# A change to a kernel

A Trainium2 kernel in Tile. Each change is traced through the code before it is run; then its result is given, and at the end why.

## The inputs

From the reference program:

~~~python
D_MODEL = 2048
BATCH = 1
SEQ = 256
DEPTH = 1
DEC_BATCH = 8
DEC_SEQ = 8
PAST_LEN = 2048
PAGE_SIZE = 128
GLA_HEADS = 4
GLA_DK = D_MODEL // 2 // GLA_HEADS
GLA_DV = D_MODEL // GLA_HEADS
GLA_GATE_RANK = 16
GLA_GATE_TAU = 16.0
GLA_CHUNK = 64
SSD_INNER = 2 * D_MODEL
SSD_HEAD_DIM = 64
SSD_HEADS = SSD_INNER // SSD_HEAD_DIM
SSD_GROUPS = 8
SSD_HPG = SSD_HEADS // SSD_GROUPS
SSD_STATE = 128
SSD_CONV = 4
SSD_CONV_DIM = SSD_INNER + 2 * SSD_GROUPS * SSD_STATE
SSD_CHUNK = 64
D_FF = ((8 * D_MODEL // 3 + 255) // 256) * 256
N_ADA = 6
EPS = 1e-6
SPLIT_SIZES = (GLA_HEADS * GLA_DK, GLA_HEADS * GLA_DK, GLA_HEADS * GLA_DV, GLA_HEADS * GLA_DV,
               GLA_GATE_RANK, SSD_INNER, SSD_CONV_DIM, SSD_HEADS, 2 * D_MODEL)
N_IN = sum(SPLIT_SIZES)
kernel_name = "hybrid_gla_ssd_adaln_decoder_step"
_first_inputs = setup_inputs
_narrow_inputs = setup_inputs
~~~

The reference program's inputs, by name, type and shape:

~~~text
x_prompt: float32 [1, 256, 2048]
x_sample: float32 [8, 8, 2048]
c_prompt: float32 [1, 2048]
c_sample: float32 [8, 2048]
state_gla: float32 [1, 8, 4, 256, 512]
state_ssm: float32 [1, 8, 64, 64, 128]
state_conv: float32 [1, 8, 3, 6144]
w_ada: float32 [1, 2048, 12288]
b_ada: float32 [1, 12288]
w_in: float32 [1, 2048, 20560]
w_gla_gate: float32 [1, 16, 1024]
b_gla_gate: float32 [1, 1024]
gla_norm: float32 [1, 512]
w_gla_proj: float32 [1, 2048, 2048]
conv_w: float32 [1, 4, 6144]
conv_b: float32 [1, 6144]
dt_bias: float32 [1, 64]
A_log: float32 [1, 64]
d_skip: float32 [1, 64]
ssd_norm: float32 [1, 4096]
w_ssd_proj: float32 [1, 4096, 2048]
w_mix_out: float32 [1, 2048, 2048]
w_ffn_in: float32 [1, 2048, 11264]
w_ffn_out: float32 [1, 5632, 2048]
final_norm: float32 [2048]
~~~

## The kernel

This version passes the check below. Parts that the changes do not touch are left out, as marked.

~~~python
from contextlib import ExitStack
import numpy as np
import concourse.bass as bass
import concourse.bacc as bacc
import concourse.tile as tile
from concourse import mybir
from concourse.bass_utils import run_bass_kernel_spmd
F32 = mybir.dt.float32
F32R = mybir.dt.float32r
I32 = mybir.dt.int32
AF = mybir.ActivationFunctionType
ALU = mybir.AluOpType
PSUM = bass.MemoryType.PSUM
DRAM = bass.MemoryType.DRAM
D = 2048
NT = 320
NP = 256
NS = 64
KT = 16
EPS = 1e-6
GH = 4
NG = 8
FFC = (8, 8, 6)
ADA_ORDER = [1, 5, 2, 6, 3, 7] + list(range(8, 24))
NQ = 21
N_S = 10
N_ST = 10
N_N = 5
GATE_Q = 1
FLUSH = 2
SPARE = (8, 16)
AHEAD0 = 4
AHEAD = 4
NORM_SLOTS = (2, 5)
S_AHEAD = 2
GLA_ORDER = ("i5", "i7", "p0", "i6", "i8", "p1", "i10", "i9", "p2", "i11")
C_MASK = 0
C_SEL = 448
C_ROW = 512
C_N = 516
E_ONES = 0
E_IDENT = 128
E_BA = 256
E_N = 352
V_GN = 0
V_SN = 4
V_FN = 36
V_DS = 52
V_CB = 84
V_CW = 132
V_N = 324
def hybrid_kernel(tc, ctx, a, o):
    nc = tc.nc
    V, S, G = nc.vector, nc.scalar, nc.gpsimd
    const = ctx.enter_context(tc.tile_pool(name="const", bufs=1))
    stage = ctx.enter_context(tc.tile_pool(name="stage", bufs=2))
    pool = ctx.enter_context(tc.tile_pool(name="pool", bufs=1))
    psum = ctx.enter_context(tc.tile_pool(name="psum", bufs=1, space=PSUM))
    dram = ctx.enter_context(tc.tile_pool(name="dram", bufs=1, space=DRAM))
    ctx.enter_context(tc.manual_schedule(engines={mybir.EngineType.PE}))
    def qtile(dt=F32, name="q"):
        t = pool.tile([128, 4, NT], dt, tag="q", bufs=NQ, name=name)
        return t
    def stile(shape, dt=F32, name="s"):
        t = pool.tile(shape, dt, tag="s", bufs=N_S, name=name)
        return t
    def ntile(shape, dt=F32, name="n"):
        t = pool.tile(shape, dt, tag="n", bufs=N_N, name=name)
        return t
    def mm_ps():
        t = psum.tile([128, 512], F32, tag="mm", bufs=4, name="mm")
        return t
    def ax_ps(name="ax"):
        t = psum.tile([128, 512], F32, tag="ax", bufs=3, name=name)
        return t
    erl = const.tile([128, E_N], F32)
    cst = const.tile([128, C_N], F32)
    vec = const.tile([128, V_N], F32)
# ... lines 79 to 82 left out
    eps_t = const.tile([128, 1], F32)
    one_t = const.tile([128, 1], F32)
    mod = const.tile([128, 96, 9], F32)
    V.memset(eps_t, EPS)
    V.memset(one_t, 1.0)
    def tt(eng, out, in0, in1, op):
        return eng.tensor_tensor(out=out, in0=in0, in1=in1, op=op)
    def act(out, in_, func, **kw):
        return S.activation(out=out, in_=in_, func=func, **kw)
    class Tensor:
        last = None
        def matmul(self, *args, **kw):
            Tensor.last = nc.tensor.matmul(*args, **kw)
        def transpose(self, *args, **kw):
            Tensor.last = nc.tensor.transpose(*args, **kw)
    T = Tensor()
    def now(x):
        if Tensor.last is not None:
            after(x, Tensor.last)
        return x
    def after(x, y):
        tc.add_manual_dep(x.ins, y.ins.name, mybir.DependencyInfo(mybir.DependencyClass.NoSync, mybir.DependencyReason.DATA),
                          reason="take the buffer no earlier than its data")
    def split(hi, lo, src, eng=V):
        first = S.copy(hi, src)
        return first, tt(eng, lo, src, hi.bitcast(F32), ALU.subtract)
    class Background:
        def __init__(self):
            self.queue = []
            self.wait = 0
        def add(self, gen):
            self.queue.append(gen)
        def tick(self):
            if self.wait > 0:
                self.wait -= 1
                return
            if self.queue:
                try:
                    self.wait = next(self.queue[0]) or 0
                except StopIteration:
                    self.queue.pop(0)
        def drain(self):
            while self.queue:
                self.wait = 0
                self.tick()
    bg = Background()
    def load_raw(src, spare=False):
        if spare:
            raw = pool.tile([128, 1024], F32, tag="q", bufs=NQ, name="araw")
        else:
            raw = stage.tile([128, 1024], F32, tag="raw", bufs=4, name="raw")
        load = nc.sync.dma_start(raw, src)
        if spare:
            now(load)
        return raw
    def split_w(raw):
        whi = stage.tile([128, 1024], F32R, tag="whi", bufs=3, name="whi")
        wlo = stage.tile([128, 1024], F32R, tag="wlo", bufs=3, name="wlo")
        return (whi, wlo), split(whi, wlo, raw)
    class Stream:
        def __init__(self, plan):
            self.plan = plan
            self.raws = []
            self.parts = []
            self.used = 0
            self.hold = []
        def fetch(self, n):
            while len(self.raws) < min(self.used + n, len(self.plan)):
                name, i, q, h = self.plan[len(self.raws)]
                self.raws.append(load_raw(a[name][i, q, :, h * 1024:(h + 1) * 1024]))
        def ahead(self, n):
            self.fetch(n)
            while len(self.parts) < min(self.used + n, len(self.plan)):
                i = len(self.parts)
                part, ops = split_w(self.raws[i])
                self.parts.append(part)
                hold = self.hold.pop(0) if self.hold else None
                for x, y in zip(ops, hold or ()):
                    after(x, y)
        def take(self, name):
            assert self.plan[self.used] == name, (self.plan[self.used], name)
            self.ahead(1)
            self.used += 1
            return self.parts[self.used - 1]
    STAGES = ((0, (0,)), (0, (1,)), (1, (0, 1)), (2, (0, 1)), (3, (0, 1)))
    COLS = (1, 2, 4, 3, 0)
    def win(i):
        return [("w_in", i, q) for q in range(4)]
    def plan():
        p = []
        for w in GLA_ORDER:
            p += win(int(w[1:])) if w[0] == "i" else [("w_gp", int(w[1:]), n) for n in range(4)]
        for g in range(NG):
            base = 12 + 5 * (g // 2)
            if g % 2 == 0:
                p += win(base)
            p += win(base + 1 + 2 * (g % 2))
            p += win(base + 2 + 2 * (g % 2))
            p += [("w_gp", 3, n) for n in range(4)] if g == 0 else [("w_sp", g - 1, n) for n in range(4)]
        for c in range(4):
            p += win(32 + c)
            if c == 0:
                p += [("w_sp", NG - 1, n) for n in range(4)]
            p += win(36 + c)
        p += [("w_mix", n, q) for n in range(4) for q in range(4)]
        c0 = 0
        for nch in FFC:
            p += [("w_fi", c0 + c, q) for c in range(nch) for q in range(4)]
            p += [("w_fo", n, c0 // 2 + q) for n in range(4) for q in range(nch // 2)]
            c0 += nch
        return [("w_in", ci, q, h) for q, halves in STAGES for ci in COLS for h in halves] + [
            w + (h,) for w in p for h in range(2)]
    stream = Stream(plan())
    c_s = const.tile([128, KT, 32], F32)
    V.memset(c_s, 0.0)
    c_raw = stile([128, KT, 9], name="c_raw")
    nc.sync.dma_start(c_raw, a["cT"])
    act(c_s[:, :, 0:9], c_raw, AF.Silu)
    class Ada:
        def __init__(self):
            self.units = []
            for h in range(2):
                for c in (0, 4):
                    self.units += [(a["w_adf"][c // 4, h, u], c, 2 * h, 2, u) for u in range(2)]
            for j, c in enumerate(ADA_ORDER):
                self.units += [(a["w_ada"][j, q], c, 0, 4, q) for q in range(4)]
            self.loaded = []
            self.parts = []
            self.ps = None
            self.hold = None
        def load(self, small=False, spare=False):
            if self.units:
                src, c, b0, nb, q = self.units.pop(0)
                if small:
                    raws = []
                    for h in range(4):
                        raw = stile([128, 512], name="araw")
                        now(nc.sync.dma_start(raw, src[:, h * 512:(h + 1) * 512]))
                        raws.append(raw)
                else:
                    raws = [load_raw(src[:, h * 1024:(h + 1) * 1024], spare or c < 8) for h in range(2)]
                self.loaded.append((c, b0, nb, q, raws))
        def mm(self):
            self.flush()
            if not self.loaded:
                return
            c, b0, nb, q, raws = self.loaded.pop(0)
            if q == 0:
                t = psum.tile([128, 512], F32, tag="ad", bufs=1, name="ad")
# ... lines 232 to 235 left out
            for j in range(m):
                T.matmul(self.ps[32 * (j % 4):32 * (j % 4) + 32, :w], c_s[:, m * q + j, :],
                         raws[j // n][:, (j % n) * w:(j % n) * w + w], start=q == 0 and j < 4,
                         stop=q == nb - 1 and j >= m - 4, tile_position=(0, 32 * (j % 4)))
            if q == nb - 1:
                part = stile([128, 512], name="adap")
                S.copy(part[:, :w], self.ps[:, :w])
                self.parts.append((c, b0, nb, part))
        def flush(self):
            while self.parts:
# ... lines 246 to 252 left out
                src = pool.tile([128, nb, 9], F32, tag="ada", bufs=1, name="strips")
                V.tensor_reduce(out=src, in_=p2[:, 0:128 * nb].rearrange("p (a j m) -> p a m j", j=4, m=32)[:, :, 0:9],
                                axis=mybir.AxisListType.X, op=ALU.add)
                if c // 4 in (1, 4):
                    x = V.scalar_tensor_tensor(out=dst, in0=src, scalar=1.0, in1=bias, op0=ALU.add, op1=ALU.add)
                else:
                    x = tt(V, dst, src, bias, ALU.add)
                if self.hold:
                    after(x, self.hold)
                    self.hold = None
                if c // 4 == 2:
                    V.tensor_scalar(out=dst, in0=dst, scalar1=0.5, scalar2=None, op0=ALU.mult)
        def busy(self):
            return bool(self.units or self.loaded)
    ada = Ada()
    def block(ps, wh, wl, xh, xl, start, stop):
        T.matmul(ps, wh, xh, start=start, stop=False)
        T.matmul(ps, wh, xl, start=False, stop=False)
        T.matmul(ps, wl, xh, start=False, stop=stop)
    def quad_mm(pss, name, xq, first, last, evac, n_ada, apart, later):
# ... lines 273 to 275 left out
        for h in range(2):
            wh, wl = stream.take(name + (h,))
            for mb in range(4):
                for k2 in range(2):
                    kk = 2 * h + k2
                    c = k2 * 512 + mb * 128
                    block(pss[mb][:, :NT], wh[:, c:c + 128], wl[:, c:c + 128],
                          xh[:, kk], xl[:, kk], first and kk == 0, last and kk == 3)
                if mb == 0:
                    stream.ahead(1 if apart and last and h == 1 else S_AHEAD)
                if h == 0 and mb == 1 and later is not None:
                    later()
                if last and h == 1 and evac is not None:
                    evac(mb, pss)
                bg.tick()
        if n_ada:
            ada.mm()
    quad_no = [0]
    ada_every = [0]
    def gemm(names, quads, evac, apart=False):
        pss = [mm_ps() for _ in range(4)]
        n = len(names)
        for q in range(n):
            quad_no[0] += 1
            xq = quads(q) if callable(quads) else quads[q]
            quad_mm(pss, names[q], xq, q == 0, q == n - 1, evac,
                    1 if ada_every[0] and len(ada.units) > 4 and quad_no[0] % ada_every[0] == 0 else 0, apart,
                    (lambda: quads(q + 1)) if callable(quads) and q + 1 < n else None)
    def rstd_from(accs, n):
        ps = ax_ps("sum")
        for i, acc in enumerate(accs):
            T.matmul(ps[:, :NT], ones, acc, start=i == 0, stop=i == len(accs) - 1)
        r = ntile([128, NT], name="rstd")
        act(r, ps[:, :NT], AF.Sqrt, scale=1.0 / n, bias=eps_t)
        V.reciprocal(r, r)
        return r
    TOK = ((0, 0), (128, 0), (192, 64))
    def rstd_sums(ps, accs):
        for tb, (t0, _) in enumerate(TOK):
            for i, acc in enumerate(accs):
                T.matmul(ps[:, tb:tb + 1], acc[:, t0:t0 + 128], ones[:, 0:1], start=i == 0, stop=i == len(accs) - 1)
    def rstd_rows(ps, n):
        v = const.tile([128, 3], F32, name="v")
        act(v, ps[:, 0:3], AF.Sqrt, scale=1.0 / n, bias=eps_t)
        V.reciprocal(v, v)
        for tb, (t0, skip) in enumerate(TOK):
            T.matmul(ps[:, 64 + t0 + skip:192 + t0], v[:, tb:tb + 1].to_broadcast([128, 128]), ident[:, skip:],
                     start=True, stop=True)
        return ps[:, 64:64 + NT]
    def sqrt_table(x):
        after(S.preload_act_table_set("sqrt_and_others"), x)
    def sq_acc(acc, src, first, eng):
        if first:
            act(acc, src, AF.Square)
        else:
            s = ntile([128, NT], name="sq")
            act(s, src, AF.Square)
            tt(eng, acc, acc, s, ALU.add)
    def bc_seq(blk):
        return mod[:, blk, 1:9].unsqueeze(2).to_broadcast([128, 8, 8])
    def seqs(t):
        return t[:, NP:NT].rearrange("p (b t) -> p b t", t=8)
    def modulate(f, hi, lo, k, b_sc, b_sh):
        act(f[:, :NP], f[:, :NP], AF.Identity, scale=mod[:, b_sc + k, 0:1], bias=mod[:, b_sh + k, 0:1])
        fs = seqs(f)
        tt(V, fs, fs, bc_seq(b_sc + k), ALU.mult)
        tt(V, fs, fs, bc_seq(b_sh + k), ALU.add)
        return split(hi[:, k], lo[:, k], f)
    dt_tok = const.tile([128, 3, 64], F32)
    cs_tok = const.tile([128, 3, 64], F32)
    nd_tok = const.tile([128, 64], F32)
    dL_tok = const.tile([128, 2, 64], F32)
    dtL_tok = const.tile([64, 64], F32)
    xs_tok = const.tile([128, 512], F32)
    ws = const.tile([128, 8, 64], F32)
    w_pad = [xs_tok, ws]
    ecs_r = const.tile([128, 64], F32)
    ecs_all = const.tile([128, 64, 8], F32)
    cs_d = dram.tile([64, NT], F32)
    def ssd_prep(xd):
        c2 = stile([64, 448], name="cst2")
        now(nc.sync.dma_start(c2, a["cst2"]))
        ee = ntile([64, NT], name="ee")
        act(ee, xd, AF.Abs)
        act(ee, ee, AF.Exp, scale=-1.0)
        eA = const.tile([64, 1], F32)
        now(act(eA, dtv[:, 1:2], AF.Exp))
        zz = ntile([64, NT], name="zz")
        V.tensor_scalar(out=zz, in0=ee, scalar1=2.0, scalar2=None, op0=ALU.add)
        V.reciprocal(zz, zz)
        tt(V, zz, ee, zz, ALU.mult)
        z2 = ee
        tt(V, z2, zz, zz, ALU.mult)
        pp = ntile([64, NT], name="pp")
        V.tensor_scalar(out=pp, in0=z2, scalar1=1.0 / 15, scalar2=1.0 / 13, op0=ALU.mult, op1=ALU.add)
        for d in (11, 9, 7, 5, 3, 1):
            tt(V, pp, pp, z2, ALU.mult)
            V.tensor_scalar(out=pp, in0=pp, scalar1=1.0 / d, scalar2=None, op0=ALU.add)
        V.scalar_tensor_tensor(out=pp, in0=pp, scalar=2.0, in1=zz, op0=ALU.mult, op1=ALU.mult)
        dt = xd
        V.scalar_tensor_tensor(out=dt, in0=xd, scalar=0.0, in1=pp, op0=ALU.max, op1=ALU.add)
        dA = ee
        V.tensor_scalar(out=dA, in0=dt, scalar1=eA, scalar2=-1.0, op0=ALU.mult, op1=ALU.mult)
        cs = zz
        V.tensor_tensor_scan(out=cs, data0=c2[:, 0:NT], data1=dA, initial=0.0, op0=ALU.mult, op1=ALU.add)
        nc.sync.dma_start(cs_d, cs)
        nd = pp
        csp = cs[:, :NP].rearrange("p (c t) -> p c t", t=128)
        css = seqs(cs)
        tt(V, nd[:, :NP].rearrange("p (c t) -> p c t", t=128), csp,
           csp[:, :, 127:128].to_broadcast([64, 2, 128]), ALU.subtract)
        tt(V, seqs(nd), css, css[:, :, 7:8].to_broadcast([64, 8, 8]), ALU.subtract)
        dL = ee
        act(dL[:, 0:128], nd[:, 0:128], AF.Exp, scale=-1.0, bias=cs[:, 255:256])
        act(dL[:, 128:], nd[:, 128:], AF.Exp, scale=-1.0)
        dtL = ntile([64, 64], name="dtL")
        tt(V, dtL, dt[:, NP:], dL[:, NP:], ALU.mult)
        last = stile([64, 64, 8], name="last")
        tt(G, last, css[:, :, 7].unsqueeze(1).to_broadcast([64, 64, 8]),
           ident[0:64, 0:64].unsqueeze(2).to_broadcast([64, 64, 8]), ALU.mult)
        yield 24
        ps = ax_ps("prep")
        for tb in range(3):
            w = 128 if tb < 2 else 64
            T.transpose(ps[:w, 64 * tb:64 * tb + 64], dt[:, 128 * tb:128 * tb + w], ident[:64, :64])
            T.transpose(ps[:w, 192 + 64 * tb:256 + 64 * tb], cs[:, 128 * tb:128 * tb + w], ident[:64, :64])
        V.tensor_copy(dt_tok[:, 0:2].rearrange("p a b -> p (a b)"), ps[:, 0:128])
        V.tensor_copy(dt_tok[0:64, 2], ps[0:64, 128:192])
        V.tensor_copy(cs_tok[:, 0:2].rearrange("p a b -> p (a b)"), ps[:, 192:320])
        V.tensor_copy(cs_tok[0:64, 2], ps[0:64, 320:384])
        yield 4
        ps = ax_ps("prep")
        T.transpose(ps[:, 0:64], nd[:, 0:128], ident[:64, :64])
        for tb in range(2):
            T.transpose(ps[:, 64 + 64 * tb:128 + 64 * tb], dL[:, 128 * tb:128 * tb + 128], ident[:64, :64])
        T.transpose(ps[0:64, 192:256], dtL, ident[:64, :64])
        T.matmul(ps[:, 320:384], c2[:, 320:448], cs_tok[0:64, 2], start=True, stop=True)
        V.tensor_copy(nd_tok, ps[:, 0:64])
# ... lines 414 to 420 left out
    def stack_stationary(R):
        hs = stile([96, 4, 128], F32R, name="hs")
        tt(G, hs, R.bitcast(F32).unsqueeze(1).to_broadcast([96, 4, 128]),
           row.unsqueeze(2).to_broadcast([96, 4, 128]), ALU.mult)
        return hs
    def quarter(i):
        return slice(32 * i, 32 * i + 32)
    def stack_v(x, hf):
        m = stile([96, 512], F32R, name="mv")
        src = x[quarter(hf)]
        S.copy(m[quarter(hf)], src)
        S.copy(m[quarter(2)], src)
        tt(V, m[quarter(1 - hf)], src, m[quarter(hf)].bitcast(F32), ALU.subtract)
        return m
    def stack_k(ps, hf, n):
        R = pool.tile([96, n, 128], F32R, tag="k", bufs=3, name="R")
        src = ps[quarter(hf), 0:128 * n].rearrange("p (a b) -> p a b", a=n)
        S.copy(R[quarter(0)], src)
        S.copy(R[quarter(1)], src)
        tt(V, R[quarter(2)], src, R[quarter(hf)].bitcast(F32), ALU.subtract)
        return [stack_stationary(R[:, i]) for i in range(n)]
    ya = [None] * 4
    yb = [None] * 4
    class GlaHead:
        r = None
    heads = [GlaHead() for _ in range(4)]
    def gla_gate(H, hd):
        gw = pool.tile([128, 256], F32, tag="k", bufs=3, name="gw")
        nc.sync.dma_start(gw[64:81], a["wg"][hd])
        d64 = ntile([128, NT], name="d64")
        now(nc.sync.dma_start(d64, a["d64"]))
        t3 = qtile(name="ge")
        H.eb, H.enb = eb, enb = t3[:, 0:2], t3[:, 2:4]
        t4 = qtile(name="gd")
        H.ed, H.qe = ed, _ = t4[:, 0:2], t4[:, 2:4]
        for kb in range(2):
            ps = ax_ps("gate")
            T.matmul(ps[:, :NT], gw[64:81, kb * 128:kb * 128 + 128], glr[64:81], start=True, stop=True)
            ab = ntile([128, NT], name="ab")
            mn = ntile([128, NT], name="mn")
            first = act(ab, ps[:, :NT], AF.Abs)
            if kb == 0:
                table = S.preload_act_table_set("natural_log_exp_and_others")
                after(table, first)
            V.tensor_scalar(out=mn, in0=ps[:, :NT], scalar1=0.0, scalar2=None, op0=ALU.min)
            after(act(ab, ab, AF.Exp, scale=-1.0), table)
            act(ab, ab, AF.Ln, bias=one_t)
# ... lines 468 to 479 left out
    def gla_begin(hd, apart=False):
        H = heads[hd]
        H.hd = hd
        H.gate = gla_gate(H, hd)
        next(H.gate)
        if not apart:
            next(H.gate)
        H.KK = []
        for kb in range(2):
            kkt = pool.tile([128, 1280], F32, tag="q", bufs=NQ, name="KK")
            now(G.memset(kkt[:, 64:128], 0.0))
            now(G.memset(kkt[:, 704:768], 0.0))
            H.KK.append(kkt)
        H.qpad = stile([128, 2, 8, 32], name="qpad")
        now(G.memset(H.qpad, 0.0))
        H.kx = stile([128, 2, 128], name="kx")
        H.kes = H.kx[:, :, 64:128]
        return H
    def gla_qk(H, mb, pss):
        kb = mb % 2
        ps = pss[mb]
        if mb < 2:
            qe, qpad = H.qe, H.qpad
            V.scalar_tensor_tensor(out=qe[:, kb], in0=ps[:, :NT], scalar=1.0 / 16, in1=H.eb[:, kb],
                                   op0=ALU.mult, op1=ALU.mult)
            for hf in range(2):
                G.tensor_copy(qpad[:, kb, 4 * hf:4 * hf + 4, 8 * hf:8 * hf + 8],
                              qe[:, kb, NP + 32 * hf:NP + 32 * hf + 32].rearrange("p (b t) -> p b t", t=8))
            return
        kk, ed, enb = H.KK[kb], H.ed, H.enb
        p4 = ps[:, :NP].rearrange("p (c t) -> p c t", t=64)
        ke = bass.AP(tensor=kk.tensor, offset=kk.offset, ap=[list(kk.ap[0]), [320, 4], [1, 64]])
        kd = bass.AP(tensor=kk.tensor, offset=kk.offset + 256, ap=[list(kk.ap[0]), [320, 4], [1, 64]])
        tt(V, kd, p4, ed[:, kb, :NP].rearrange("p (c t) -> p c t", t=64), ALU.mult)
        tt(V, ke, p4, enb[:, kb, :NP].rearrange("p (c t) -> p c t", t=64), ALU.mult)
        tt(V, H.kes[:, kb], ps[:, NP:NT], enb[:, kb, NP:], ALU.mult)
        tt(V, H.kx[:, kb, 0:64], ps[:, NP:NT], ed[:, kb, NP:], ALU.mult)
        for i in (1, 2, 3):
            G.tensor_scalar(out=kk[:, 256 * (i + 1):256 * (i + 1) + 64 * i],
                            in0=kk[:, 256 * i:256 * i + 64 * i],
                            scalar1=H.eb[:, kb, 64 * i + 63:64 * i + 64], scalar2=None, op0=ALU.mult)
    class States:
        def __init__(self, srcs, dsts):
            self.srcs, self.dsts = srcs, dsts
            self.tiles = []
            self.stored = 0
        def load(self, n):
            while len(self.tiles) < min(len(self.srcs), n):
                st = pool.tile([128, 512], F32, tag="st", bufs=N_ST, name="st")
                now(nc.sync.dma_start(st, self.srcs[len(self.tiles)]))
                self.tiles.append(st)
        def read(self, ps, stationary, n, start, stop):
            self.load(4 * n + 8)
            for j in range(4):
                T.matmul(ps[32 * j:32 * j + 32, :], stationary[j], self.tiles[4 * n + j],
                         start=start, stop=stop, tile_position=(0, 32 * j))
        def update(self, n, j, k, v, apply):
            i = 4 * n + j
            ps = ax_ps("upd")
            T.matmul(ps, k, v, start=True, stop=True)
            apply(self.tiles[i], ps)
            self.store(i - 1)
        def store(self, n):
            while self.stored < n:
                now(nc.sync.dma_start(self.dsts[self.stored], self.tiles[self.stored]))
                self.stored += 1
    def gla_work(H):
        hd, vT, KK, qe, kx = H.hd, H.vT, H.KK, H.qe, H.kx
        order = [(4 * hf + j, kb) for hf in range(2) for kb in range(2) for j in range(4)]
        states = States([a["S_gla"][hd, b, kb] for b, kb in order], [o["gla_s"][hd, b, kb] for b, kb in order])
        yield 6 if hd else 12
        states.load(4)
        yield 4
        psK = ax_ps("kT")
        for kb in range(2):
            T.transpose(psK[0:64, 128 * kb:128 * kb + 128], kx[:, kb, 0:64], ident)
        ps = ax_ps("vT")
        for mb in range(4):
            T.transpose(ps[0:64, 128 * mb:128 * mb + 128], vT[:, mb, NP:], ident)
        S.copy(xs_tok[0:64], ps[0:64])
        hst = [stack_k(psK, hf, 2) for hf in range(2)]
        yield 4
        psA = ax_ps("inter")
        for n in range(4):
            hf, kb = divmod(n, 2)
            if kb == 0:
                mv = stack_v(xs_tok, hf)
            states.read(psA, [H.qpad[:, kb, 4 * hf + j] for j in range(4)], n, n == 0, n == 3)
            yield 1
            for j in range(4):
                tok = NP + 8 * (4 * hf + j) + 7
                def decay(st, ps, kb=kb, tok=tok):
                    V.scalar_tensor_tensor(out=st, in0=st, scalar=H.eb[:, kb, tok:tok + 1], in1=ps,
                                           op0=ALU.mult, op1=ALU.add)
                states.update(n, j, hst[hf][kb][:, j], mv, decay)
                yield 1
        inter = stile([128, 512], name="inter")
        S.copy(inter, psA)
        yield 1
        states.store(16)
        vt = []
        for tb in range(2):
            ps = ax_ps("vT")
            for mb in range(4):
                T.transpose(ps[:, 128 * mb:128 * mb + 128], vT[:, mb, 128 * tb:128 * tb + 128], ident)
            v = stile([128, 512], name="vtok")
            S.copy(v, ps)
            vt.append(v)
            yield
        att = stile([128, 448], name="att")
        now(G.memset(att, 0.0))
        ps = ax_ps("att")
# ... lines 592 to 604 left out
        yield
        k4 = stile([128, 2, 256], name="k4")
        for sb in range(2):
            ps = ax_ps("k4")
# ... lines 609 to 612 left out
        oT = qtile(name="oT")
        ss = ntile([128, NT], name="ss")
        for mb in range(4):
            c = slice(128 * mb, 128 * mb + 128)
# ... lines 617 to 624 left out
        yield 4
        while H.r is None:
            yield
        rs = rstd_from([ss], 512)
        H.hi = qtile(F32R, name="ohi")
        H.lo = qtile(F32R, name="olo")
        for mb in range(4):
# ... lines 632 to 635 left out
        for kb in range(2):
            ps = ax_ps("fin")
            for sb in range(2):
                T.matmul(ps, k4[:, sb, 128 * kb:128 * kb + 128], vt[sb], start=sb == 0, stop=sb == 1)
                yield
            fs = stile([128, 512], name="fs")
            S.copy(fs, ps)
            nc.sync.dma_start(o["gla_p"][hd, kb], fs)
    def accumulate(acc_q, mb, ps, first):
        dst = acc_q[:, mb]
        if first:
            S.copy(dst, ps[:, :NT])
        else:
            tt(V, dst, dst, ps[:, :NT], ALU.add)
    def project(w, g, hl, acc_q, first, name):
        for n in range(4):
            if first:
                yt = qtile(name=name)
                acc_q[n] = yt
            gemm([(w, g, n)], [hl], lambda mb, pss, n=n: accumulate(acc_q[n], mb, pss[mb], first))
    def gla_proj(H):
        project("w_gp", H.hd, (H.hi, H.lo), ya, H.hd == 0, "ya")
    nc.sync.dma_start(erl, a["erl"])
    xq = []
# ... lines 660 to 663 left out
    for _ in range(4):
        ada.load()
    acc = ntile([128, NT], name="ss")
    for k in range(KT):
        sq_acc(acc, xq[k // 4][:, k % 4], k == 0, V)
    r1 = rstd_from([acc], D)
    def normed(q, h):
        part = xq[q][:, 2 * h:2 * h + 2]
        return tt(V, part, part, r1.unsqueeze(1).to_broadcast([128, 2, NT]), ALU.mult)
# ... lines 673 to 678 left out
    dtv = const.tile([64, 2], F32)
    now(nc.sync.dma_start(dtv, a["dtv"]))
    hq = []
    def next_h(q, ks):
        if q == len(hq):
            hi = qtile(F32R, name="hh")
            lo = qtile(F32R, name="hl")
            hq.append((hi, lo))
        hi, lo = hq[q]
        for k in ks:
            ops = modulate(xq[q][:, k], hi, lo, k, 16 + 4 * q, 4 * q)
        return ops
    stream.fetch(4)
    for _ in range(AHEAD0):
        ada.load()
    cols = {ci: qtile(name="col") for ci in COLS}
    for t in w_pad:
        G.memset(t, 0.0)
    glr = const.tile([128, NT], F32)
    V.memset(glr[64:96], 1.0)
    stream.hold = [None, next_h(0, (0, 1))]
    for si, (q, halves) in enumerate(STAGES):
        hi, lo = hq[q]
        n_units = 4 if si == 0 else 8 if si < 4 else 0
        slots = 4 * len(COLS) * len(halves)
        spare = SPARE[len(halves) - 1]
        slot = 0
        done = 0
        if si < 4:
            nq, nh = STAGES[si + 1]
        if si == 4:
            m_ps = ax_ps("misc")
            for i in range(KT):
                block(m_ps[0:80, :NT], mhi[:, 80 * i:80 * i + 80], mlo[:, 80 * i:80 * i + 80],
                      hq[i // 4][0][:, i % 4], hq[i // 4][1][:, i % 4], i == 0, i == KT - 1)
            V.tensor_copy(glr[64:80], m_ps[64:80, :NT])
            xd = glr[0:64]
            V.tensor_scalar(out=xd, in0=m_ps[0:64, :NT], scalar1=dtv[:, 0:1], scalar2=None, op0=ALU.add)
        for ci in COLS:
            dst = cols[ci]
            stream.fetch(len(halves) + 4)
            if si == 4 and ci == 2:
                gla_begin(0)
            pss = [mm_ps() for _ in range(4)]
            for n, h in enumerate(halves):
                wh, wl = stream.take(("w_in", ci, q, h))
                for mb in range(4):
                    for k2 in range(2):
                        kk = 2 * h + k2
                        c = k2 * 512 + mb * 128
                        block(pss[mb][:, :NT], wh[:, c:c + 128], wl[:, c:c + 128], hi[:, kk], lo[:, kk],
                              n == 0 and k2 == 0, n == len(halves) - 1 and k2 == 1)
                    if n == len(halves) - 1:
                        if mb == 0:
                            stream.ahead(2)
                        accumulate(dst, mb, pss[mb], si == 0)
                    slot += 1
                    if si < 4 and slot in NORM_SLOTS[:len(nh)]:
                        now(normed(nq, nh[NORM_SLOTS.index(slot)]))
                    if len(ada.units) > 64 and len(ada.loaded) < AHEAD:
                        ada.load()
                    if done < n_units and (done + 1) * (slots - spare) <= slot * n_units:
                        ada.mm()
                        done += 1
                    elif si < 4 and slot == slots - spare + FLUSH:
                        ada.flush()
                        next_h(nq, [2 * h + k for h in nh for k in range(2)])
                        if si == 3:
                            mraw = qtile(name="mraw").rearrange("p a b -> p (a b)")
                            now(nc.sync.dma_start(mraw, a["w_misc"]))
                            mhi = qtile(F32R, name="mhi").rearrange("p a b -> p (a b)")
                            mlo = qtile(F32R, name="mlo").rearrange("p a b -> p (a b)")
                            split(mhi, mlo, mraw)
    r0, vT0, qk1, vT1 = cols[2], cols[1], cols[3], cols[4]
    qk0 = [cols[0][:, i] for i in range(4)]
    H = heads[0]
    for mb in range(4):
        gla_qk(H, mb, qk0)
    H.vT = vT0
    H = gla_begin(1)
    H.vT = vT1
    for mb in range(4):
        gla_qk(H, mb, [qk1[:, i] for i in range(4)])
    for mb in range(4):
        act(r0[:, mb], r0[:, mb], AF.Silu)
    heads[0].r = r0
    bg.add(gla_work(heads[0]))
    def gla_qk_gemm(hd):
        H = gla_begin(hd, True)
        def quads(q):
            if q == GATE_Q:
                next(H.gate, None)
            return hq[q]
        gemm(win(3 * hd), quads, lambda mb, pss: gla_qk(H, mb, pss))
    def gla_v_gemm(hd):
        H = heads[hd]
        H.vT = qtile(name="vT")
        gemm(win(3 * hd + 1), hq, lambda mb, pss: S.copy(H.vT[:, mb], pss[mb][:, :NT]))
    def gla_r_gemm(hd):
        H = heads[hd]
        r = qtile(name="r")
        def evac(mb, pss):
            act(r[:, mb], pss[mb][:, :NT], AF.Silu)
            if mb == 3:
                H.r = r
        gemm(win(3 * hd + 2), hq, evac)
    def gla_next(hd):
        bg.drain()
        bg.add(gla_work(heads[hd]))
        gla_proj(heads[hd - 1])
    gla_r_gemm(1)
    gla_v_gemm(2)
    gla_next(1)
    bg.add(ssd_prep(xd))
    gla_qk_gemm(2)
    gla_r_gemm(2)
    gla_next(2)
    gla_v_gemm(3)
    gla_qk_gemm(3)
    gla_next(3)
    gla_r_gemm(3)
    prev = heads[3]
    ada_every[0] = 2
    def conv_evac(ck, dst, cvs, cvo):
        def f(mb, pss):
            ps = pss[mb]
            u = stile([128, 352], name="u")
            us = u[:, 259:347].rearrange("p (b t) -> p b t", t=11)
            first = S.copy(u[:, 3:259], ps[:, :NP])
            after(G.memset(u[:, 0:3], 0.0), first)
            after(G.tensor_copy(us[:, :, 0:3], cvs[:, mb].rearrange("p (b t) -> p b t", t=3)), first)
            S.copy(us[:, :, 3:11], seqs(ps))
            G.tensor_copy(cvo[:, mb, 0:3], u[:, 256:259])
            G.tensor_copy(cvo[:, mb, 3:27].rearrange("p (b t) -> p b t", t=3), us[:, :, 8:11])
            i = 4 * ck + mb
            cw = V_CW + 4 * i
            av = ntile([128, 352], name="cacc")
            V.tensor_scalar(out=av[:, 0:344], in0=u[:, 0:344], scalar1=vec[:, cw:cw + 1],
                            scalar2=vec[:, V_CB + i:V_CB + i + 1], op0=ALU.mult, op1=ALU.add)
            for k in (1, 2, 3):
                V.scalar_tensor_tensor(out=av[:, 0:344], in0=u[:, k:k + 344], scalar=vec[:, cw + k:cw + k + 1],
                                       in1=av[:, 0:344], op0=ALU.mult, op1=ALU.add)
            act(dst[:, mb, :NP], av[:, 0:256], AF.Silu)
            act(seqs(dst[:, mb]), av[:, 259:347].rearrange("p (b t) -> p b t", t=11)[:, :, 0:8], AF.Silu)
            if mb == 3:
                nc.sync.dma_start(o["conv_o"][ck], cvo)
        return f
    def conv_gemm(ck, wi, name):
        cvs = pool.tile([128, 4, 24], F32, tag="cvs", bufs=1, name="cvs")
        now(nc.sync.dma_start(cvs, a["conv_s"][ck]))
        cvo = pool.tile([128, 4, 27], F32, tag="cvo", bufs=1, name="cvo")
        dst = qtile(name=name)
        gemm(win(wi), hq, conv_evac(ck, dst, cvs, cvo))
        return dst
    def bc8(x):
        return x.unsqueeze(2).to_broadcast([x.shape[0], 8, 64])
    def v8(x):
        return x.rearrange("p (h d) -> p h d", d=64)
    class SsdGroup:
        pass
    def ssd_work(W):
# ... lines 840 to 844 left out
        cpad = pool.tile([128, 8, 32], F32, tag="k", bufs=3, name="cpad")
# ... lines 846 to 855 left out
        for mb in range(4):
            T.transpose(ps[0:64, 128 * mb:128 * mb + 128], xs[:, mb, NP:], ident)
        xl = stile([64, 512], name="xl")
        tt(V, v8(xl), v8(ps[0:64]), bc8(dtL_tok[:, hsl]), ALU.mult)
        tt(V, v8(xs_tok[0:64]), v8(ps[0:64]), bc8(dt_tok[0:64, 2, hsl]), ALU.mult)
        yield 4
        psA = ax_ps("inter")
        for hf in range(2):
# ... lines 864 to 877 left out
            for j in range(4):
                states.update(hf, j, hst[hf][:, j], mv, lambda st, ps: tt(V, st, st, ps, ALU.add))
                yield 1
        inter = stile([128, 512], name="inter")
        tt(V, v8(inter), v8(psA), bc8(ecs_r[:, hsl]), ALU.mult)
        yield 1
# ... lines 884 to 887 left out
        T.matmul(ps[0:64, 384:448], Bc[:, 256:320], Cc[:, 256:320], start=True, stop=True)
        cb = stile([128, 448], name="cb")
        tt(V, cb[:, 0:384], ps[:, 0:384], mask[:, 0:384], ALU.mult)
        tt(V, cb[0:64, 384:448], ps[0:64, 384:448], mask[0:64, 384:448], ALU.mult)
        wt = ws[0:64]
        for i in range(2):
            now(tt(V, wt[:, 4 * i:4 * i + 4], csb[i][0:64, :, NP:],
                   cs_tok[0:64, 2, 8 * g + 4 * i:8 * g + 4 * i + 4].unsqueeze(2).to_broadcast([64, 4, 64]),
                   ALU.subtract))
        V.tensor_scalar(out=wt, in0=wt, scalar1=0.0, scalar2=None, op0=ALU.min)
        act(wt, wt, AF.Exp)
        tt(V, wt, wt, cb[0:64, 384:448].unsqueeze(1).to_broadcast([64, 8, 64]), ALU.mult)
        yield
        xdt = []
        for tb in range(2):
            ps = ax_ps("xT")
            for mb in range(4):
                T.transpose(ps[:, 128 * mb:128 * mb + 128], xs[:, mb, 128 * tb:128 * tb + 128], ident)
            xt = stile([128, 512], name="xdt")
            tt(V, v8(xt), v8(ps), bc8(dt_tok[:, tb, hsl]), ALU.mult)
            xdt.append(xt)
            yield
        ps = ax_ps("bT")
        for tb in range(2):
            T.transpose(ps[:, 128 * tb:128 * tb + 128], Bc[:, 128 * tb:128 * tb + 128], ident)
        bt = stile([128, 2, 128], name="bt")
        S.copy(bt, ps[:, 0:256].rearrange("p (a b) -> p a b", a=2))
        xL = []
        for tb in range(2):
            xl = stile([128, 512], name="xL")
            tt(G, v8(xl), v8(xdt[tb]), bc8(dL_tok[:, tb, hsl]), ALU.mult)
            xL.append(xl)
        yield 3
        ps = ax_ps("fin")
        for tb in range(2):
            T.matmul(ps, bt[:, tb], xL[tb], start=tb == 0, stop=tb == 1)
            yield
        fs = stile([128, 512], name="fs")
        S.copy(fs, ps)
        nc.sync.dma_start(o["ssm_p"][g], fs)
        def weights(h):
            cbr = csb[h // 4][:, h % 4]
            hh = 8 * g + h
            w = pool.tile([128, 384], F32, tag="w", bufs=4, name="w")
            now(act(w[:, 0:128], cbr[:, 0:128], AF.Relu, scale=-1.0, bias=cs_tok[:, 0, hh:hh + 1]))
            now(act(w[:, 128:256], cbr[:, 128:256], AF.Relu, scale=-1.0, bias=nd_tok[:, hh:hh + 1]))
            now(act(w[:, 256:384], cbr[:, 128:256], AF.Relu, scale=-1.0, bias=cs_tok[:, 1, hh:hh + 1]))
            act(w, w, AF.Exp, scale=-1.0)
            tt(G, w, w, cb[:, 0:384], ALU.mult)
            return w
        ahead = [weights(0), weights(1)]
        yield 4
        for j in range(4):
# ... lines 941 to 943 left out
            w = [ahead.pop(0), ahead.pop(0)]
            for cols, lhs, rhs, first in (
                    (slice(0, 256), xdt[0], lambda e: w[e][:, 0:256], True),
                    (slice(128, 256), xdt[1], lambda e: w[e][:, 256:384], False),
                    (slice(256, 320), xs_tok, lambda e: ws[:, 2 * j + e], True),
                    (slice(256, 320), inter, lambda e: sel, False)):
                for e in range(2):
                    h = 2 * j + e
                    T.matmul(ps[64 * e:64 * e + 64, cols], lhs[:, 64 * h:64 * h + 64], rhs(e), start=first,
                             stop=not first, tile_position=(0, 64 * e))
            i = 4 * g + j
            V.scalar_tensor_tensor(out=xs[:, j], in0=xs[:, j], scalar=vec[:, V_DS + i:V_DS + i + 1],
                                   in1=ps[:, :NT], op0=ALU.mult, op1=ALU.add)
            yield 4
    def ssd_finish(W):
        g, xs = W.g, W.xs
        while not W.zdone:
            yield
        ss = ntile([128, NT], name="ss")
        for j in range(4):
            tt(V if j == 3 else G, xs[:, j], xs[:, j], W.z[:, j], ALU.mult)
            sq_acc(ss, xs[:, j], j == 0, V)
        yield 8
# ... lines 967 to 975 left out
    def ssd_proj(W):
        project("w_sp", W.g, (W.hi, W.lo), yb, W.g == 0, "yb")
    ya_d = dram.tile([4, 128, 4, NT], F32)
    bcm = None
    wprev = None
    for g in range(NG):
        gp, gi = g // 2, g % 2
        if gi == 0:
            bcm = conv_gemm(3 * gp, 12 + 5 * gp, "bcm")
        W = SsdGroup()
        W.g, W.bcm = g, bcm
        W.xs = conv_gemm(3 * gp + 1 + gi, 12 + 5 * gp + 1 + 2 * gi, "xs")
        W.zdone = False
        bg.drain()
        bg.add(ssd_work(W))
        bg.add(ssd_finish(W))
        W.z = qtile(name="z")
        def evac_z(mb, pss):
            act(W.z[:, mb], pss[mb][:, :NT], AF.Silu)
            W.zdone = mb == 3
        gemm(win(12 + 5 * gp + 2 + 2 * gi), hq, evac_z)
        if g == 0:
            gla_proj(prev)
            for n in range(4):
                nc.sync.dma_start(ya_d[n], ya[n])
        else:
            ssd_proj(wprev)
        wprev = W
    mq = []
    for c in range(4):
        m = qtile(name="m")
        now(nc.sync.dma_start(m, ya_d[c]))
        def evac_a(mb, pss, m=m):
            t = ntile([128, NT], name="th")
            act(t, pss[mb][:, :NT], AF.Tanh, scale=0.5)
            V.scalar_tensor_tensor(out=m[:, mb], in0=t, scalar=1.0, in1=m[:, mb], op0=ALU.add, op1=ALU.mult)
        gemm(win(32 + c), hq, evac_a)
        if c == 0:
            bg.drain()
            ssd_proj(wprev)
        hi = qtile(F32R, name="mhi")
        lo = qtile(F32R, name="mlo")
        def evac_b(mb, pss, m=m, c=c, hi=hi, lo=lo):
            t = ntile([128, NT], name="th")
            act(t, pss[mb][:, :NT], AF.Tanh, scale=0.5)
            V.scalar_tensor_tensor(out=yb[c][:, mb], in0=t, scalar=1.0, in1=yb[c][:, mb],
                                   op0=ALU.add, op1=ALU.mult)
            tt(V, m[:, mb], m[:, mb], yb[c][:, mb], ALU.add)
            split(hi[:, mb], lo[:, mb], m[:, mb])
        gemm(win(36 + c), hq, evac_b)
        mq.append((hi, lo))
    def residual(dst, ps, blk):
        V.scalar_tensor_tensor(out=dst[:, :NP], in0=ps[:, :NP], scalar=mod[:, blk, 0:1], in1=dst[:, :NP],
                               op0=ALU.mult, op1=ALU.add)
        t = pool.tile([128, 8, 8], F32, tag="rs", bufs=2, name="rt")
        tt(V, t, seqs(ps), bc_seq(blk), ALU.mult)
        return tt(V, seqs(dst), seqs(dst), t, ALU.add)
    def last_apart(accs, src, i):
        if i < KT - 1:
            sq_acc(accs[0], src, i == 0, G if i == 12 else V)
            return None
        sq = ntile([128, NT], name="sq")
        accs.append(sq)
        return act(sq, src, AF.Square)
    x1, xf = [], []
    def scale2(f, k, n=3):
        act(f[:, k, :NP], x1[n][:, k, :NP], AF.Identity, scale=mod[:, 64 + 4 * n + k, 0:1])
        tt(V, seqs(f[:, k]), seqs(x1[n][:, k]), bc_seq(64 + 4 * n + k), ALU.mult)
    acc2 = ntile([128, NT], name="ss")
    accs2 = [acc2]
    for n in range(4):
# ... lines 1047 to 1051 left out
        def evac_m(mb, pss, x=x, n=n, f=f):
            done = residual(x[:, mb], pss[mb], 32 + 4 * n + mb)
            sq = last_apart(accs2, x[:, mb], 4 * n + mb)
            if n == 3:
                if mb == 0:
                    sqrt_table(done)
                if mb == 3:
                    stream.hold = [(sq, done)]
                return
            scale2(f, mb, n)
# ... lines 1062 to 1073 left out
    def ada_end():
        yield 2
        ada.flush()
    bg.add(ada_end())
    h2 = []
    def next_h2(q):
        if q == len(h2):
# ... lines 1081 to 1083 left out
            for k in range(4):
# ... lines 1085 to 1094 left out
                tt(V, lo[:, k, NP:], f[:, k, NP:], hi[:, k, NP:].bitcast(F32), ALU.subtract)
                if q == 0 and k == 1:
                    stream.hold = [(x, y)]
            h2.append((hi, lo))
        return h2[q]
    acc3 = ntile([128, NT], name="ss")
    accs3 = [acc3]
    c0 = 0
    for pi, nch in enumerate(FFC):
# ... lines 1104 to 1108 left out
        for c in range(nch):
            def evac_f(mb, pss, c=c):
                if mb < 2:
                    return
                i = 2 * c + mb - 2
                hi, lo = aq[i // 4]
                t = ntile([128, NT], name="sg")
                act(t, pss[mb - 2][:, :NT], AF.Silu)
                tt(V, t, t, pss[mb][:, :NT], ALU.mult)
                split(hi[:, i % 4], lo[:, i % 4], t)
            gemm([("w_fi", c0 + c, q) for q in range(4)], next_h2, evac_f)
        for n in range(4):
            def evac_o(mb, pss, n=n, pi=pi):
                x = x1[n][:, mb]
                done = residual(x, pss[mb], 80 + 4 * n + mb)
                if pi == len(FFC) - 1 and n == 3 and mb == 0:
                    sqrt_table(done)
                if pi == len(FFC) - 1:
                    last_apart(accs3, x, 4 * n + mb)
                    S.mul(x, x, vec[:, V_FN + 4 * n + mb:V_FN + 4 * n + mb + 1])
# ... lines 1129 to 1138 left out
def _pack(w):
    k, n = w.shape
    return np.ascontiguousarray(
        w.reshape(k // 512, 4, 128, n // 512, 512).transpose(3, 0, 2, 1, 4)).reshape(n // 512, k // 512, 128, 2048)
def _cols(v):
    return np.ascontiguousarray(v.reshape(-1, 128).T)
def _constants():
    c = np.zeros((128, C_N), np.float32)
    c2 = np.zeros((64, 448), np.float32)
    s = np.arange(128)[:, None]
    t = np.arange(256)[None, :]
    c[:, C_MASK:C_MASK + 256] = s <= t
    c[:, C_MASK + 256:C_MASK + 384] = s + 128 <= t[:, 128:]
    q = np.arange(64)
    c[:64, C_MASK + 384:C_MASK + 448] = (q[:, None] <= q[None, :]) & (q[:, None] // 8 == q[None, :] // 8)
    r = np.arange(128)
    for tok in range(64):
# ... lines 1156 to 1168 left out
def _conv_blocks():
    order = []
    for gp in range(4):
        g0, g1 = 2 * gp, 2 * gp + 1
        order += [32 + g0, 40 + g0, 32 + g1, 40 + g1]
        order += [4 * g0 + i for i in range(4)] + [4 * g1 + i for i in range(4)]
    return np.array(order)
def kernel(**inputs):
# ... lines 1177 to 1200 left out
    arr["w_misc"] = np.ascontiguousarray(wm.reshape(16, 128, 80).transpose(1, 0, 2)).reshape(128, 1280)
    cols = []
    for h in range(4):
        cols += [w[:, oq + 256 * h:oq + 256 * h + 256], w[:, ok + 256 * h:ok + 256 * h + 256],
                 w[:, ov + 512 * h:ov + 512 * h + 512], w[:, orr + 512 * h:orr + 512 * h + 512]]
    for gp in range(4):
# ... lines 1207 to 1230 left out
    a = {k: nc.dram_tensor(k, v.shape, mybir.dt.from_np(v.dtype), kind="ExternalInput").ap()
         for k, v in arr.items()}
    o = {k: nc.dram_tensor(k, s, F32, kind="ExternalOutput").ap() for k, s in outs.items()}
# ... lines 1234 to 1254 left out
~~~

## The check

Each version is built for the chip and then run in the instruction-level simulator with its race detector on. The run must end, and the outputs must be finite and agree with the reference within bounds. A version can fail by a data race, a semaphore race, a deadlock, NaN or inf, wrong values, a read of memory that it has not written, or a refusal by the build. The simulator fills memory that was never written with NaN and refuses most reads of bytes that still belong to an earlier tile. Tile gives a tile its slot at its first write; tiles of one tag take their slots in the order in which the code first writes them, while other ready work may be reordered; a deadlock over slots is found when the kernel is built.

## Change 1, to the kernel above

~~~diff
--- before.py
+++ after.py
@@ -165,7 +165,7 @@
             self.used += 1
             return self.parts[self.used - 1]
     STAGES = ((0, (0,)), (0, (1,)), (1, (0, 1)), (2, (0, 1)), (3, (0, 1)))
-    COLS = (1, 2, 4, 3, 0)
+    COLS = (0, 1, 2, 3, 4)
     def win(i):
         return [("w_in", i, q) for q in range(4)]
     def plan():
@@ -355,18 +355,18 @@
     def ssd_prep(xd):
         c2 = stile([64, 448], name="cst2")
         now(nc.sync.dma_start(c2, a["cst2"]))
-        ee = ntile([64, NT], name="ee")
+        ee = stile([64, NT], name="ee")
         act(ee, xd, AF.Abs)
         act(ee, ee, AF.Exp, scale=-1.0)
         eA = const.tile([64, 1], F32)
         now(act(eA, dtv[:, 1:2], AF.Exp))
-        zz = ntile([64, NT], name="zz")
+        zz = stile([64, NT], name="zz")
         V.tensor_scalar(out=zz, in0=ee, scalar1=2.0, scalar2=None, op0=ALU.add)
         V.reciprocal(zz, zz)
         tt(V, zz, ee, zz, ALU.mult)
         z2 = ee
         tt(V, z2, zz, zz, ALU.mult)
-        pp = ntile([64, NT], name="pp")
+        pp = stile([64, NT], name="pp")
         V.tensor_scalar(out=pp, in0=z2, scalar1=1.0 / 15, scalar2=1.0 / 13, op0=ALU.mult, op1=ALU.add)
         for d in (11, 9, 7, 5, 3, 1):
             tt(V, pp, pp, z2, ALU.mult)
@@ -388,7 +388,7 @@
         dL = ee
         act(dL[:, 0:128], nd[:, 0:128], AF.Exp, scale=-1.0, bias=cs[:, 255:256])
         act(dL[:, 128:], nd[:, 128:], AF.Exp, scale=-1.0)
-        dtL = ntile([64, 64], name="dtL")
+        dtL = stile([64, 64], name="dtL")
         tt(V, dtL, dt[:, NP:], dL[:, NP:], ALU.mult)
         last = stile([64, 64, 8], name="last")
         tt(G, last, css[:, :, 7].unsqueeze(1).to_broadcast([64, 64, 8]),
@@ -547,7 +547,7 @@
         hd, vT, KK, qe, kx = H.hd, H.vT, H.KK, H.qe, H.kx
         order = [(4 * hf + j, kb) for hf in range(2) for kb in range(2) for j in range(4)]
         states = States([a["S_gla"][hd, b, kb] for b, kb in order], [o["gla_s"][hd, b, kb] for b, kb in order])
-        yield 6 if hd else 12
+        yield 6
         states.load(4)
         yield 4
         psK = ax_ps("kT")
@@ -697,6 +697,17 @@
     glr = const.tile([128, NT], F32)
     V.memset(glr[64:96], 1.0)
     stream.hold = [None, next_h(0, (0, 1))]
+    def first_head(ci, mb):
+        H = heads[0]
+        if ci == 0:
+            gla_qk(H, mb, [cols[0][:, i] for i in range(4)])
+        elif ci == 1 and mb == 3:
+            H.vT = cols[1]
+            bg.add(gla_work(H))
+        elif ci == 2:
+            act(cols[2][:, mb], cols[2][:, mb], AF.Silu)
+            if mb == 3:
+                H.r = cols[2]
     for si, (q, halves) in enumerate(STAGES):
         hi, lo = hq[q]
         n_units = 4 if si == 0 else 8 if si < 4 else 0
@@ -714,10 +725,11 @@
             V.tensor_copy(glr[64:80], m_ps[64:80, :NT])
             xd = glr[0:64]
             V.tensor_scalar(out=xd, in0=m_ps[0:64, :NT], scalar1=dtv[:, 0:1], scalar2=None, op0=ALU.add)
+            bg.add(ssd_prep(xd))
         for ci in COLS:
             dst = cols[ci]
             stream.fetch(len(halves) + 4)
-            if si == 4 and ci == 2:
+            if si == 4 and ci == 0:
                 gla_begin(0)
             pss = [mm_ps() for _ in range(4)]
             for n, h in enumerate(halves):
@@ -732,7 +744,11 @@
                         if mb == 0:
                             stream.ahead(2)
                         accumulate(dst, mb, pss[mb], si == 0)
+                        if si == 4:
+                            first_head(ci, mb)
                     slot += 1
+                    if si == 4:
+                        bg.tick()
                     if si < 4 and slot in NORM_SLOTS[:len(nh)]:
                         now(normed(nq, nh[NORM_SLOTS.index(slot)]))
                     if len(ada.units) > 64 and len(ada.loaded) < AHEAD:
@@ -749,20 +765,11 @@
                             mhi = qtile(F32R, name="mhi").rearrange("p a b -> p (a b)")
                             mlo = qtile(F32R, name="mlo").rearrange("p a b -> p (a b)")
                             split(mhi, mlo, mraw)
-    r0, vT0, qk1, vT1 = cols[2], cols[1], cols[3], cols[4]
-    qk0 = [cols[0][:, i] for i in range(4)]
-    H = heads[0]
-    for mb in range(4):
-        gla_qk(H, mb, qk0)
-    H.vT = vT0
+    qk1, vT1 = cols[3], cols[4]
     H = gla_begin(1)
     H.vT = vT1
     for mb in range(4):
         gla_qk(H, mb, [qk1[:, i] for i in range(4)])
-    for mb in range(4):
-        act(r0[:, mb], r0[:, mb], AF.Silu)
-    heads[0].r = r0
-    bg.add(gla_work(heads[0]))
     def gla_qk_gemm(hd):
         H = gla_begin(hd, True)
         def quads(q):
@@ -789,7 +796,6 @@
     gla_r_gemm(1)
     gla_v_gemm(2)
     gla_next(1)
-    bg.add(ssd_prep(xd))
     gla_qk_gemm(2)
     gla_r_gemm(2)
     gla_next(2)
~~~

### Trace

1. The diff, hunk by hunk.
   - `COLS` becomes `(0, 1, 2, 3, 4)`. It drives `plan()` and the stage loop.
   - In `ssd_prep`, `ee`, `zz`, `pp` and `dtL` move from tag "n" (5 slots) to tag "s" (10 slots).
   - `gla_work` yields 6 for every head.
   - `first_head(ci, mb)` is new: `gla_qk` on `cols[0]`, `H.vT` and `bg.add(gla_work(H))`, Silu in place on `cols[2]`, `H.r`.
   - `bg.add(ssd_prep(xd))` moves to the start of stage 4, and the later add is removed.
   - `gla_begin(0)` runs at `ci == 0`.
   - In stage 4, `first_head` follows each accumulate, and `bg.tick()` follows each slot.
   - The block after the loop that did head 0 is removed.

2. Does the weight stream still agree? `plan()` and `for ci in COLS` read the same tuple, and `take` asserts each name. Stage 4 takes `("w_in", 0, 3, 0)`, `("w_in", 0, 3, 1)`, `("w_in", 1, 3, 0)` and so on, as planned. The tiles in `cols` are keyed by `ci`, so 0 stays qk0, 1 stays vT0, 2 stays r0, 3 stays qk1 and 4 stays vT1.

3. Is the gate ready when `gla_qk` runs? `V.tensor_copy(glr[64:80], m_ps[64:80, :NT])` and the memset of `glr[64:96]` are traced before the column loop. `gla_begin(0)` then calls `next(H.gate)` twice. Part of `gla_gate` is left out; the old code also called `gla_begin(0)` and then `gla_qk`, so both needed `eb`, `enb` and `ed` complete after the second `next`. `first_head(0, mb)` first runs at h = 1, after `accumulate(dst, mb, ...)` of the last stage. It reads only block mb, which that line has just finished. For mb = 0, 1, `qe` and `qpad` are written after the `qpad` memset. For mb = 2, 3, `KK` and `kx` are written.

4. Are the operands legal? `gla_qk` receives `cols[0][:, i]`, which is SBUF as in the old code, and GpSimd reads `qe` and `KK` only, never PSUM. The `ssd_prep` tiles keep their shapes and start at partition 0, so VectorE's two SBUF inputs start in one quadrant. `[64, 320]` fits in an "s" slot, which already holds `[128, 512]`.

5. Ticks. Stage 4 has 5 columns × 2 halves × 4 blocks = 40 ticks. Tick 1 runs `ssd_prep` to `yield 24`. Ticks 2 to 25 wait. Tick 26 runs the transposes of dt and cs, then `yield 4`. Tick 31 runs the third part; its end (414 to 420) is left out. `gla_work` is queued at `ci == 1`, mb = 3, which is slot 16, before that slot's tick. It stands behind prep, so it starts at tick 32 or later. Its first line captures `H.vT`, `H.KK`, `H.qe` and `H.kx`, all set by slot 16. `H.r` comes at slot 24, and the body spins on `while H.r is None` in any case. If prep ends at 31, tick 32 yields 6, tick 39 loads four states, and the four waits end inside `gla_r_gemm(1)`.

6. Tag "s": could prep and head 0 exceed 10 slots and lock? Entering stage 4, the `adap` parts should be gone. There are 8 + 22 × 4 = 96 units, and those with c < 8 number 8 + 24 = 32. Stages 0 to 3 consume 4 + 8 + 8 + 8 = 28; lines 673 to 678 are left out and may hold the other four. The flush at slot 26 of stage 3 follows that stage's last `mm`. First writes in stage 4 are `qpad0`, then `c2`, `ee`, `zz`, `pp`, `dtL`, `last`, then `kx0`: 8. If prep lingers past the loop, `gla_begin(1)` adds `qpad1` and `kx1`, giving exactly 10. No TensorE instruction that frees a slot waits for an eleventh on the printed lines. The `hs` tiles come only after prep has left the queue, which returns five or more slots. Four `hs` plus four pads plus two `mv` make 10, the old loading of that body.

7. Tag "q" has 21 slots. At stage 4: 8 in `hq`, 5 in `cols`, plus `mhi` and `mlo` until the misc matmuls, which precede `gla_begin(0)` on TensorE. `xq` was last read by `next_h` in stage 3 and `mraw` by its split. Adding `ge`, `gd` and two `KK` gives 17, or 19 with `mhi` and `mlo`. `gla_begin(1)` adds 4, giving 21 even if `cols[0]` is counted, though its last reader is now earlier. Then `r` takes a freed slot: `cols[0]` and `cols[3]` end with the two `gla_qk` passes, which wait for no later matmul. `oT` takes the other, and `vT` a slot that `gla_work(0)` has freed. `oT` comes after the attention and k4 steps of `gla_work(0)`, whose lines are partly left out, and after `vT0`'s last printed transpose. TensorE keeps program order, so that release is not behind the request.

8. Tag "n". The gate uses `d64` and, per kb, `ab` and `mn`: 5 slots at most on the printed lines. Prep would have added four long-lived ones beside these, but it now holds none. This closes the suspicion behind the tag move.

9. PSUM: 4 "mm", 3 "ax" and 1 "ad" make 8 banks. Prep's transposes at ticks 26 and 31 fall between matmuls of open groups, but they go to "ax" banks. The Trainium skill says a `first_mm` clears bits only in its own bank and quadrants, so the "mm" sums survive. `m_ps` is evacuated by two VectorE reads, needing no later matmul. The two "gate" tiles and the "prep" tiles follow in order.

10. Does prep corrupt `glr`? `dt = xd` writes `glr[0:64]`, while the gates of heads 0 to 3 read `glr[64:81]`, which is disjoint. `xd` is produced by the `tensor_scalar` before `bg.add`. The in-place dt write is tracked against the earlier Abs read. `dtv` was loaded before the loop.

11. Does shared scratch collide? `xs_tok` was zeroed before stage 0, and `gla_work(0)` writes rows 0 to 63 later. The printed prep lines do not touch it. Tag "k" (3) gives `gw0`, `gw1`, then two `R`; each `gw` ends at its gate matmuls, before the `R` writes. `cs_d`, `dt_tok` and `cs_tok` are produced earlier than before, and the printed consumers in `ssd_work` come much later.

12. Does Silu on `cols[2]` come too early? It follows the stage 4 accumulate of the same mb. Nothing accumulates there again, and `H.r` is set at mb = 3. `gla_next(1)` still drains work(0) before `gla_proj(heads[0])`. Removing the late prep only shortens the queue for head 2, since `gla_next(2)` drained it there anyway.

13. Weighing. No printed line reads an unwritten tile, and the order of values is unchanged. The riskiest change is the "s" occupancy of prep beside two heads' pads. It tops out at 10, and the queue order prep, then `gla_work`, closes it. The remaining doubt lies in the omitted ends of `ssd_prep` and `gla_gate`. The forecast is a pass.

Verdict before the run: it passes the check (chance of passing: 85 in 100).

### Result

The version passed the check. It also gave the right result on a Trainium2 chip.

## Why change 1 passed

A near version deadlocked:

~~~text
DeadlockException: Deadlock detected!
Tile KK_3387 (needed by I-3388, InstMemset from kernel.py::490) is waiting for a slot of tag 'q' of pool 'pool' (bufs=21); all of that tag's slots are held by KK_2294, KK_2297, col_254, gd_2262, gd_3370, ge_2261, ge_3369, hh_1158, hh_1592, hh_259, hh_772, hl_1159, hl_1593, hl_260, hl_773, r_2323, vT_2652, ya_3057, ya_3126, ya_3206, ya_3288.
Tile whi_3834 (needed by I-3836, InstTensorCopy from kernel.py::107) is waiting for a slot of tag 'whi' (without tag= or offset=, a tile's tag is its name) of pool 'stage' (bufs=3); all of that tag's slots are held by whi_3683, whi_3733, whi_3796.
[cut]
~~~

From that version to this one:

~~~diff
--- before.py
+++ after.py
@@ -122,6 +122,6 @@
                 except StopIteration:
                     self.queue.pop(0)
-        def drain(self, keep=None):
-            while self.queue and self.queue[0] is not keep:
+        def drain(self):
+            while self.queue:
                 self.wait = 0
                 self.tick()
@@ -356,10 +356,10 @@
         c2 = stile([64, 448], name="cst2")
         now(nc.sync.dma_start(c2, a["cst2"]))
-        ee = ntile([64, NT], name="ee")
+        ee = stile([64, NT], name="ee")
         act(ee, xd, AF.Abs)
         act(ee, ee, AF.Exp, scale=-1.0)
         eA = const.tile([64, 1], F32)
         now(act(eA, dtv[:, 1:2], AF.Exp))
-        zz = ntile([64, NT], name="zz")
+        zz = stile([64, NT], name="zz")
         V.tensor_scalar(out=zz, in0=ee, scalar1=2.0, scalar2=None, op0=ALU.add)
         V.reciprocal(zz, zz)
@@ -367,5 +367,5 @@
         z2 = ee
         tt(V, z2, zz, zz, ALU.mult)
-        pp = ntile([64, NT], name="pp")
+        pp = stile([64, NT], name="pp")
         V.tensor_scalar(out=pp, in0=z2, scalar1=1.0 / 15, scalar2=1.0 / 13, op0=ALU.mult, op1=ALU.add)
         for d in (11, 9, 7, 5, 3, 1):
@@ -389,5 +389,5 @@
         act(dL[:, 0:128], nd[:, 0:128], AF.Exp, scale=-1.0, bias=cs[:, 255:256])
         act(dL[:, 128:], nd[:, 128:], AF.Exp, scale=-1.0)
-        dtL = ntile([64, 64], name="dtL")
+        dtL = stile([64, 64], name="dtL")
         tt(V, dtL, dt[:, NP:], dL[:, NP:], ALU.mult)
         last = stile([64, 64, 8], name="last")
@@ -726,4 +726,5 @@
             xd = glr[0:64]
             V.tensor_scalar(out=xd, in0=m_ps[0:64, :NT], scalar1=dtv[:, 0:1], scalar2=None, op0=ALU.add)
+            bg.add(ssd_prep(xd))
         for ci in COLS:
             dst = cols[ci]
@@ -766,6 +767,4 @@
                             split(mhi, mlo, mraw)
     qk1, vT1 = cols[3], cols[4]
-    prep = ssd_prep(xd)
-    bg.add(prep)
     H = gla_begin(1)
     H.vT = vT1
@@ -792,5 +791,5 @@
         gemm(win(3 * hd + 2), hq, evac)
     def gla_next(hd):
-        bg.drain(prep if hd == 1 else None)
+        bg.drain()
         bg.add(gla_work(heads[hd]))
         gla_proj(heads[hd - 1])
~~~

The tightest place is tag "q" at `gla_begin(2)`. Eight `hq` tiles, four `ya`, head 2's `vT`, head 1's six (`ge`, `gd`, two `KK`, `vT1`, `r`) and head 2's four make 23 for 21 slots, so head 1 must give two back. `bg.add(ssd_prep(xd))` in stage 4 lets `bg.drain()` in `gla_next(1)` empty the queue, and `gla_work(heads[1])` starts at once. On the printed yields its last decay, reading `ge`, comes at tick 56, and its `vT1` transposes at ticks 60 and 61. `gla_proj` gives 32 ticks and `gla_qk_gemm(2)` 30 more before its `mb == 2` evacuation writes into the first `KK`, whose slot the memset in `gla_begin(2)` has asked for.

The near version kept `prep` unfinished with `bg.drain(prep if hd == 1 else None)`, and head 1's work queued behind what was left of its `yield 24` and `yield 4`. The message lists the slots: `KK_3387` waits while the 21 holders include the older `KK`, `ge`, `gd`, `col_254` and `r_2323`. Likely their last readers, or the matmuls those readers wait for, stood on TensorE, in program order, behind matmuls that needed head 2's evacuation; the stuck `whi_3834` fits. The message gives the slot shortage; the queue order comes from the code. The earlier kernel added prep after `gla_work(heads[1])`.

The trace in hindsight. Step 7 came nearest: it counts tag "q" and uses TensorE's program order, but goes on from head 1's 21 only to `r`, `vT` and `oT`, and never counts `gla_begin(2)`, where 23 are wanted. Step 13 calls "s" occupancy the riskiest change; the near run shows the queue order against tag "q" was the tight one. Step 12 keeps the drain but not what it protects.

One clause of step 4 is false: "GpSimd reads `qe` and `KK` only"; it also reads `H.eb` through `scalar1=H.eb[...]`, still SBUF.

Steps 3, 5, 7, 8 and 13 rest partly on left-out lines. The pass settles the doubt about the ends of `ssd_prep` and `gla_gate` for this build; the chip result was reported separately.

To carry over. When background work moves in a shared queue, count each tag at the next head's begin, and check that the earlier head's last readers are traced before TensorE work that depends on the new tiles.
